# A change to a kernel

A Trainium2 kernel in Tile. Each change is traced through the code before it is run; then its result is given, and at the end why.

## The inputs

From the reference program:

~~~python
D_MODEL = 1024
BATCH = 1
SEQ = 2048
DEPTH = 1
DEC_BATCH = 8
DEC_SEQ = 1
PAST_LEN = 16384
PAGE_SIZE = 128
D_MIX = D_MODEL
C_CONV = D_MIX // 2
CONV_WIDTH = 31
DN_HEADS = 4
DN_DK = (D_MIX - C_CONV) // DN_HEADS
DN_DV = DN_DK
DN_QK = DN_HEADS * DN_DK
DN_V = DN_HEADS * DN_DV
QKV_COLS = 2 * DN_QK + DN_V
SHORT_CONV = 4
DN_CHUNK = 64
N_MEM = 256
MEM_HEADS = 4
MEM_HD = D_MODEL // MEM_HEADS
D_FF = -(-8 * D_MODEL // (3 * 256)) * 256
O_GLU_A = 0
O_GLU_B = C_CONV
O_QKV = 2 * C_CONV
O_Z = O_QKV + QKV_COLS
O_BETA = O_Z + DN_V
O_DECAY = O_BETA + DN_HEADS
IN_COLS = O_DECAY + DN_HEADS
kernel_name = 'hymba_conformer_gdn_memxattn_step'
~~~

The reference program's inputs, by name, type and shape:

~~~text
x_prompt: float32 [1, 2048, 1024]
x_sample: float32 [8, 1, 1024]
mem_prompt: float32 [1, 256, 1024]
cache_conv: float32 [1, 8, 30, 512]
state_short_conv: float32 [1, 8, 3, 1536]
state_delta: float32 [1, 8, 4, 128, 128]
cache_mem_k: float32 [1, 8, 256, 4, 256]
cache_mem_v: float32 [1, 8, 256, 4, 256]
norm_mix: float32 [1, 1024]
w_in: float32 [1, 1024, 3080]
conv_w: float32 [1, 31, 512]
conv_b: float32 [1, 512]
conv_ln_g: float32 [1, 512]
conv_ln_b: float32 [1, 512]
sc_w: float32 [1, 4, 1536]
a_log: float32 [1, 4]
dt_bias: float32 [1, 4]
dn_norm: float32 [1, 128]
w_out: float32 [1, 1024, 1024]
norm_mem_q: float32 [1, 1024]
norm_mem_kv: float32 [1, 1024]
w_mq: float32 [1, 1024, 1024]
w_mk: float32 [1, 1024, 1024]
w_mv: float32 [1, 1024, 1024]
w_mo: float32 [1, 1024, 1024]
norm_ffn: float32 [1, 1024]
w_gate: float32 [1, 1024, 2816]
w_up: float32 [1, 1024, 2816]
w_down: float32 [1, 2816, 1024]
norm_f: float32 [1024]
~~~

## The kernel

This version passes the check below. Parts that the changes do not touch are left out, as marked.

~~~python
from contextlib import ExitStack
import concourse.bass as bass
import concourse.tile as tile
from concourse import mybir
from concourse.masks import make_identity
from concourse._compat import with_exitstack
F32 = mybir.dt.float32
F32R = mybir.dt.float32r
AF = mybir.ActivationFunctionType
ALU = mybir.AluOpType
AX = mybir.AxisListType
P = 128
D = 1024
KC = D // P
SEQ = 2048
TB = 512
NB = SEQ // TB
NT = TB // P
DEC = 8
CC = 512
CW = 31
H = 4
# ... lines 23 to 25 left out
NM = 256
MH = 4
MD = 256
DFF = 2816
NF = DFF // P
O_QKV = 1024
# ... lines 32 to 34 left out
SLACK = 2000.0
# ... lines 36 to 38 left out
)
PAIRS = [(b, b + 1) for b in range(0, NB, 2)]
NG = NF // 2
NW = 6
# ... lines 43 to 48 stand in the diff
KA = 5
NPA = 5
DSL = 1000.0
NSL = 300.0
NRAW = 4
class Clock:
    def __init__(self):
        self.at = {"pe": 0.0, "act": 0.0, "dve": 0.0, "pool": 0.0, "sp": 0.0, "dma": 0.0}
# ... lines 57 to 59 left out
        self.held = set()
    def when(self, aps):
        return max([self.ready.get(a.name, 0.0) for a in aps], default=0.0)
    def bank_free(self, tag):
        names, n = self.ring.get(tag, []), self.nbank[tag]
        if len(names) < n:
            return 0.0
        last = names[-n]
        return self.used[last] + 60 if last in self.used and last not in self.held else float("inf")
    def run(self, eng, ns, ins, out, lat=70.0):
        t = max(self.at[eng], self.when(ins), self.ready.get("free " + out.name, 0.0))
        self.at[eng] = t + ns
# ... lines 72 to 109 left out
class Sched:
# ... lines 111 to 114 left out
        self.room = {}
# ... lines 116 to 119 left out
    def add(self, gen, slack=-20.0, first=False):
        lane = [gen, self.vt, gen.__name__, slack]
        self.lanes.insert(0 if first else len(self.lanes), lane)
        return lane
# ... lines 124 to 136 left out
    def tick(self):
        if self.busy:
            return
        self.busy = True
        for lane in list(self.lanes):
            while lane[0] is not None and self.due(lane[1], lane[3]):
                try:
                    w = next(lane[0])
                    if isinstance(w, (int, float)):
                        w = self.vt + max(w, 1.0)
                    elif not (isinstance(w, (tuple, list)) or callable(w)):
                        w = [w]
                    lane[1] = w
                except StopIteration:
                    lane[0] = None
                    self.lanes.remove(lane)
                if isinstance(lane[1], tuple) and lane[1][0] == "dve":
                    break
        self.busy = False
    def wait(self, until):
# ... lines 157 to 163 left out
    def until(self, cond, why):
        t0 = self.vt
        while not cond():
            assert not self.busy
            self.hook()
            self.tick()
            if not cond():
                self.clock.at["pe"] += 50.0
                if self.vt > t0 + 2e6:
                    raise RuntimeError(why)
    def finish(self, *lanes):
        for lane in lanes:
            self.until(lambda: lane[0] is None, "finish " + lane[2])
# ... lines 177 to 182 left out
def hybrid_step(ctx: ExitStack, tc: tile.TileContext, i: dict, o: list):
    nc = tc.nc
    C = Clock()
    V, A, G = Engine(nc.vector, "dve", C), Engine(nc.scalar, "act", C), Engine(nc.gpsimd, "pool", C)
    GS = nc.gpsimd
    S = Sched(C)
    def dma(out, in_, after=0.0):
        nc.sync.dma_start(out=out, in_=in_)
        n = 4
        for x in out.shape:
            n *= x
        C.at["sp"] = max(C.at["sp"] + 60, C.when([in_]), after)
        C.at["dma"] = max(C.at["dma"], C.at["sp"] + 1100) + max(n / 360.0, 60.0)
        C.ready[out.name] = max(C.ready.get(out.name, 0.0), C.at["dma"] + 1650)
        C.used[in_.name] = max(C.used.get(in_.name, 0.0), C.at["dma"])
    def mm(out, lhsT, rhs, start, stop, skip=False):
        n = elems(rhs)
        four = lhsT.dtype == F32 or n < 256
        S.wait(max(C.when([lhsT, rhs]), C.ready.get("free " + out.name, 0.0) if start else 0.0))
        nc.tensor.matmul(out, lhsT, rhs, start=start, stop=stop)
        C.run("pe", 3 + max(n, 64) * (4 if four else 1) / 2.4, [lhsT, rhs], out, 90.0)
    def transpose(out, in_, identity):
        S.wait(max(C.when([in_]), C.ready.get("free " + out.name, 0.0)))
        nc.tensor.transpose(out, in_, identity)
        C.run("pe", 110.0, [in_], out, 90.0)
    cst = ctx.enter_context(tc.tile_pool(name="cst", bufs=1))
    sm = ctx.enter_context(tc.tile_pool(name="sm", bufs=2))
    wpool = ctx.enter_context(tc.tile_pool(name="wpool", bufs=NW))
    rpool = ctx.enter_context(tc.tile_pool(name="rpool", bufs=NRAW))
    t2pool = ctx.enter_context(tc.tile_pool(name="t2pool", bufs=NT2))
    cpool = ctx.enter_context(tc.tile_pool(name="cpool", bufs=2))
    apool = ctx.enter_context(tc.tile_pool(name="apool", bufs=NACT))
    psum = ctx.enter_context(tc.tile_pool(name="psum", bufs=1, space=bass.MemoryType.PSUM))
    dram = ctx.enter_context(tc.tile_pool(name="dram", bufs=1, space=bass.MemoryType.DRAM))
# ... lines 217 to 221 left out
    live = {"t2": set(), "act": set()}
    S.room = {"t2": lambda: NT2 - len(live["t2"]), "act": lambda: NACT - len(live["act"])}
    def t2(name, shape=(P, TB), dt=F32):
        n = 1
        for x in shape[1:]:
            n *= x
        t = t2pool.tile([P, W2], dt, tag="t2", name=nm(name))
        live["t2"].add(t.name)
        assert len(live["t2"]) <= NT2, sorted(live["t2"])
        v = t[: shape[0], :n]
        if len(shape) == 3:
            v = v.rearrange("p (a b) -> p a b", a=shape[1])
        return v
    def act(name):
        t = apool.tile([P, 2, TB + DEC], F32R, tag="act", name=nm(name))
        live["act"].add(t.name)
        assert len(live["act"]) <= NACT, sorted(live["act"])
        return t
    def drop(*tiles):
        for t in tiles:
            kind = "t2" if t.name in live["t2"] else "act"
            live[kind].remove(t.name)
    def need(kind, n):
        S.until(lambda: S.room[kind]() >= n, "need " + kind)
    def ps(name, tag="s", shape=(P, TB)):
        n = 1
        for x in shape[1:]:
            n *= x
        t = psum.tile([P, 512], F32, tag=tag, name=nm(name), bufs=C.nbank[tag])
        v = t[: shape[0], :n]
        at = C.bank_free(tag)
        C.ready["free " + v.name] = 0.0 if at == float("inf") else at
        C.ring.setdefault(tag, []).append(v.name)
        if len(shape) == 3:
            v = v.rearrange("p (a b) -> p a b", a=shape[1])
        elif len(shape) == 4:
            v = v.rearrange("p (a b c) -> p a b c", a=shape[1], b=shape[2])
        return v
    def small(name, shape, tag=None, bufs=None, dt=F32):
        return sm.tile(list(shape), dt, tag=tag or name, name=nm(name), bufs=bufs)
    def const(name, shape, dt=F32):
        return cst.tile(list(shape), dt, tag=name, name=name)
# ... lines 264 to 270 left out
    vcol_at, rows = {}, 0
# ... lines 272 to 279 left out
    ident = const("ident", [P, P])
# ... lines 281 to 286 left out
    def vcol(name, k):
        return vcol_t[:, vcol_at[name] + k : vcol_at[name] + k + 1]
    def vcols(name, n):
        return vcol_t[:, vcol_at[name] : vcol_at[name] + n]
    plan = []
    def cols(w, c0):
        for half in range(2):
            plan.append((w, "c", c0, half))
    def rows_(w, r0s, c0, wd=TB):
        for r in r0s:
            plan.append((w, "r", r, c0))
    CAT = [4, 5, 6, 7, 0, 1, 2, 3]
    STEPS = ("h0", "h1", "h2", "z0", "h3", "z1", "g0", "g1", "z2", "g2", "g3", "z3")
    for pair in PAIRS:
        for st in STEPS:
            k = int(st[1])
            if st[0] == "h":
                at = [O_QKV // P + g + k for g in (H, 0, 2 * H)]
# ... lines 305 to 310 left out
            elif st[0] == "z":
                cols("w_in", O_Z // P + k)
            else:
                cols("w_in", CC // P + k)
                cols("w_in", k)
# ... lines 316 to 321 stand in the diff
                for m in range(2):
                    plan.append((w, "q", m, tuple(order[4 * half : 4 * half + 4])))
        else:
            rows_(w, order, 0)
        for m in range(2 if dec else 4, KC):
            for half in range(2):
                plan.append((w, "q", m, tuple(order[4 * half : 4 * half + 4])))
    def gate_up_plan(f):
        cols("w_gate", f)
        cols("w_up", f)
# ... lines 332 to 343 stand in the diff
            if g + 1 < NG:
                gate_up_plan(2 * g + 2)
            if pair != PAIRS[-1] or g < NG - 2:
# ... lines 347 to 352 stand in the diff
            self.raw, self.done, self.tiles = {}, {}, {}
            self.limit = len(plan)
            self.pool_lo = True
        def load(self):
            j = self.ld
# ... lines 358 to 377 stand in the diff
            j = self.sp
            r = self.raw.pop(j)
# ... lines 380 to 386 stand in the diff
            self.tiles[j] = t
            self.sp += 1
        def pump(self):
            while self.ld < min(len(plan), self.limit) and self.ld < self.sp + NRAW:
# ... lines 391 to 395 left out
        def get(self, *key):
            j = self.gt
            assert plan[j] == key, (plan[j], key)
            self.pump()
            if self.sp <= j and self.sp >= self.fr + NW:
                S.until(lambda: self.sp < self.fr + NW, "weight slots")
            while self.sp <= j:
                if self.ld <= self.sp:
                    self.load()
                assert self.sp < self.fr + NW, "weight slots"
                self.split()
            self.gt += 1
            return self.tiles.pop(j)
        def free(self, n):
            self.fr += n
            self.pump()
    convs, chains = [], []
    ws = WS()
    S.hook = ws.pump
    def tick():
        ws.pump()
        S.tick()
    def get_cols(w, c0):
        return [ws.get(w, "c", c0, half) for half in range(2)]
    def wk(wt, part, kc):
        return wt[kc // 4][:, part, (kc % 4) * P : (kc % 4 + 1) * P]
    def split_ps(src, dst_hi, dst_lo, scale=None):
        if scale is None:
            A.activation(out=dst_hi, in_=src, func=AF.Copy)
            V.tensor_tensor(out=dst_lo, in0=src, in1=dst_hi.bitcast(F32), op=ALU.subtract)
        else:
            A.activation(out=dst_hi, in_=src, func=AF.Copy, scale=scale)
            V.scalar_tensor_tensor(out=dst_lo, in0=src, scalar=scale, in1=dst_hi.bitcast(F32), op0=ALU.mult, op1=ALU.subtract)
# ... lines 429 to 433 left out
        return [(pts[0], 0, TB)], None
    def pm(name, shape=(P, TB), more=()):
        tags = ["mm", *more]
        if not any(c[0] is not None for c in convs):
# ... lines 438 to 443 stand in the diff
        spans = spans_of(dec) if dec else [(0, TB)]
        more = ["s"] if dec and ("late" not in src or "rsb" in src) else []
        pts = [pm(name, (P, hi - lo), more) for lo, hi in spans]
        for n_, k in enumerate(ks):
            if k not in src:
                S.until(lambda: k in src, "operand " + name)
            three(pts, wk(wt, 0, first + n_), wk(wt, 1, first + n_), src[k], spans, n_ == 0, n_ == len(ks) - 1)
            tick()
        ws.free(free)
        return parts(pts, dec)
    def three(pts, wh, wl, x, spans, first, last):
        for w_, part in ((wh, 0), (wh, 1), (wl, 0)):
            for pt, (lo, hi) in zip(pts, spans):
                mm(pt, w_, x[:, part, lo:hi], first and w_ is wh and part == 0, last and w_ is wl)
    def square(x, n=TB):
        j = t2("sqj")[:, :n]
        A.activation(out=j, in_=x, func=AF.Square, scale=1.0 / 32.0)
# ... lines 461 to 465 left out
        pt = ps("pss", shape=(P, nt))
# ... lines 467 to 471 left out
        V.tensor_scalar(out=m, in0=pt, scalar1=1e-6, scalar2=None, op0=ALU.add)
        r = small("rs1", [P, nt], bufs=3)
        G.tensor_tensor(out=r, in0=m, in1=ex[:, 8 : 8 + nt], op=ALU.pow)
# ... lines 475 to 481 left out
        V.tensor_tensor(out=dg, in0=bc(ident, 1, [P, nt, P]), in1=bc(r, 2, [P, nt, P]), op=ALU.mult)
        yield dg
        yield ("ps", "s")
        pb = ps("prs", shape=(P, n))
        mm(pb, ones, dg.rearrange("p t j -> p (t j)"), True, True)
        drop(dg)
        A.activation(out=rb_, in_=pb, func=AF.Copy)
# ... lines 489 to 492 left out
    def norm_raw(xs, gain, res, keep, split=True, rows_too=False, adder=None, spare=RES):
        acc = None
        for k, (ok, x) in enumerate(xs):
            yield ok
            x = x()
            yield x
# ... lines 499 to 505 stand in the diff
            if not keep:
                drop(x)
            if acc is None:
# ... lines 509 to 516 left out
    def norm_in(b, res, go=1):
        xs = []
# ... lines 519 to 568 left out
        V.tensor_scalar(out=m[:n, :], in0=pc[:n, :], scalar1=scale, scalar2=eps, op0=ALU.mult, op1=ALU.add)
        r = small("tbr", [P, 1], bufs=1)
        G.tensor_tensor(out=r[:n, :], in0=m[:n, :], in1=ex[:n, 8:9], op=ALU.pow)
        dg = small("tbd", [64, 64], bufs=1)
        V.tensor_scalar(out=dg[:n, :n], in0=ident[:n, :n], scalar1=r[:n, :], scalar2=None, op0=ALU.mult)
# ... lines 574 to 578 left out
    xd = const("xd", [P, KC, DEC])
    def dec_norm(gain, h):
        sq = small("dsq", [P, KC, DEC], bufs=1)
        V.tensor_tensor(out=sq, in0=xd, in1=xd, op=ALU.mult)
        yield sq
        pb = yield from tiny_bcast_rsqrt([sq[:, k, :] for k in range(KC)], DEC, 1, 1.0 / D, 1e-6, "dn")
        V.tensor_tensor(out=h, in0=xd, in1=bc(pb, 1, [P, KC, DEC]), op=ALU.mult)
        V.tensor_tensor(out=h, in0=h, in1=bc(vcols(gain, KC), 2, [P, KC, DEC]), op=ALU.mult)
    def ride1(h, a):
        hi, lo = a[:, 0, TB : TB + DEC], a[:, 1, TB : TB + DEC]
        V.tensor_copy(out=hi, in_=h)
        V.tensor_tensor(out=lo, in0=h, in1=hi.bitcast(F32), op=ALU.subtract)
    def dec_ride(h, hT):
        for kc in range(KC):
            ride1(h[:, kc, :], hT[kc])
    def dec_split(h, hd):
        n = h.shape[1]
        V.tensor_copy(out=hd[:, :n, 0:DEC], in_=h)
        V.tensor_tensor(out=hd[:, :n, DEC:16], in0=h, in1=hd[:, :n, 0:DEC].bitcast(F32), op=ALU.subtract)
    hd_mix = const("hd_mix", [P, KC, 16], F32R)
# ... lines 599 to 605 stand in the diff
        dma(xd, i["xsT"])
        yield xd
        yield from dec_norm("norm_mix", hdn)
        dec_split(hdn, hd_mix)
        hdn_ready.append(1)
# ... lines 611 to 613 left out
        for kc in range(KC):
            mm(pb_, hd_mix[:, kc, 0:DEC], wbd[:, kc, :], kc == 0, False)
            mm(pb_, hd_mix[:, kc, DEC:16], wbd[:, kc, :], False, kc == KC - 1)
        V.tensor_copy(out=bd_dec, in_=pb_)
# ... lines 618 to 622 left out
        V.scalar_tensor_tensor(out=nx, in0=x, scalar=-1.0, in1=x, op0=ALU.mult, op1=ALU.min)
        e = s_("e")
        A.activation(out=e, in_=nx, func=AF.Exp)
        den = s_("den")
        V.tensor_scalar(out=den, in0=e, scalar1=2.0, scalar2=None, op0=ALU.add)
        V.reciprocal(out=den, in_=den)
        s = s_("s")
        V.tensor_tensor(out=s, in0=e, in1=den, op=ALU.mult)
        s2 = s_("s2")
        V.tensor_tensor(out=s2, in0=s, in1=s, op=ALU.mult)
        q = s_("q")
        V.tensor_scalar(out=q, in0=s2, scalar1=1.0 / 17.0, scalar2=None, op0=ALU.mult)
        for k in (15, 13, 11, 9, 7, 5, 3):
            V.scalar_tensor_tensor(out=q, in0=q, scalar=1.0 / k, in1=s2, op0=ALU.add, op1=ALU.mult)
        V.scalar_tensor_tensor(out=q, in0=q, scalar=1.0, in1=s, op0=ALU.add, op1=ALU.mult)
        rl = s_("rl")
        V.tensor_scalar(out=rl, in0=x, scalar1=0.0, scalar2=None, op0=ALU.max)
        V.scalar_tensor_tensor(out=q, in0=q, scalar=2.0, in1=rl, op0=ALU.mult, op1=ALU.add)
# ... lines 641 to 643 left out
        V.tensor_tensor(out=out, in0=q, in1=nb_, op=ALU.mult)
# ... lines 645 to 650 left out
        A.activation(out=u, in_=pdec[:, 4:8, :], func=AF.Sigmoid)
        bdd = small("bdd", [DEC, 8], bufs=1)
        V.tensor_tensor(out=bdd, in0=bd_dec[:, 0:8], in1=bd_dec[:, 8:16], op=ALU.add)
        eb = small("eb", [DEC, 8], bufs=1)
        A.activation(out=eb[:, 4:8], in_=bdd[:, 0:4], func=AF.Sigmoid)
        V.tensor_tensor(out=u, in0=u, in1=pdec[:, 0:4, :], op=ALU.mult)
# ... lines 657 to 679 left out
        V.tensor_tensor(out=t_, in0=u, in1=cw[:, :, CW - 1 : CW].broadcast_to([P, 4, DEC]), op=ALU.mult)
        V.tensor_tensor(out=c, in0=c, in1=t_, op=ALU.add)
        V.tensor_tensor(out=c, in0=c, in1=bc(vcols("conv_b", 4), 2, [P, 4, DEC]), op=ALU.add)
        yield c
        yield ("ps", "s")
        pm = ps("pm", shape=(P, DEC))
# ... lines 686 to 688 left out
        V.tensor_scalar(out=mean, in0=pm, scalar1=1.0 / CC, scalar2=None, op0=ALU.mult)
        V.tensor_tensor(out=c, in0=c, in1=bc(mean, 1, [P, 4, DEC]), op=ALU.subtract)
        V.tensor_tensor(out=t_, in0=c, in1=c, op=ALU.mult)
        yield t_
        pb_ = yield from tiny_bcast_rsqrt([t_[:, k, :] for k in range(4)], DEC, 4, 1.0 / CC, 1e-5, "ln")
        V.tensor_tensor(out=c, in0=c, in1=bc(pb_, 1, [P, 4, DEC]), op=ALU.mult)
        V.tensor_tensor(out=c, in0=c, in1=bc(vcols("conv_ln_g", 4), 2, [P, 4, DEC]), op=ALU.mult)
        V.tensor_tensor(out=c, in0=c, in1=bc(vcols("conv_ln_b", 4), 2, [P, 4, DEC]), op=ALU.add)
        A.activation(out=c, in_=c, func=AF.Silu)
        V.tensor_copy(out=hcat[:, 0:4, :], in_=c)
# ... lines 699 to 701 left out
        pr = t2("pr2", (P, 12, 24))
# ... lines 703 to 705 left out
        V.tensor_tensor(out=prv, in0=prv, in1=bc(scw[:, :, 0:3], 2, [P, 12, DEC, 3]), op=ALU.mult)
        V.tensor_reduce(out=qkv, in_=pr.rearrange("p c (b t) -> p c b t", t=3), op=ALU.add, axis=AX.X)
# ... lines 708 to 974 left out
    def dn_front(h, b, sc, prev, out):
# ... lines 976 to 1067 left out
        W = t2("W", (P, NT, P))
# ... lines 1069 to 1076 left out
        for s in LEV:
# ... lines 1078 to 1100 left out
            W = t2("W", (P, NT, P))
# ... lines 1102 to 1105 left out
    def dn_chain(h, b, f, sc, prev, out):
# ... lines 1107 to 1164 left out
        V.scalar_tensor_tensor(out=zs, in0=pt, scalar=vcol("dn_norm", 0), in1=zs, op0=ALU.mult, op1=ALU.mult)
        dma(catT[4 + h][:, b * TB : (b + 1) * TB], zs)
        drop(osc, zs)
        cat_done.add((h, b))
    def conv_tail(k, sg):
# ... lines 1170 to 1188 stand in the diff
        yield lambda: cat is None or len(cat) == KC
        for k in range(KC):
            yield ("t2", 1 + RES)
            xs.append(t2("x"))
# ... lines 1193 to 1260 left out
    uT = [dram.tile([P, HALO + SEQ], F32, tag=f"uT{k}", name=f"uT{k}") for k in range(4)]
    cvT = dram.tile([4, P, SEQ], F32, tag="cvT", name="cvT")
    catc = dram.tile([4, P, SEQ], F32, tag="catc", name="catc")
    catT = [catc[k] for k in range(4)] + [dram.tile([P, SEQ], F32, tag=f"catT{k}", name=f"catT{k}") for k in range(4, 8)]
# ... lines 1265 to 1272 stand in the diff
    zw = [dram.tile([32, 2064], F32, tag=f"zw{k}", name=f"zw{k}") for k in range(NZ)]
    zt_ = [dram.tile([32, 2064], F32, tag=f"zt{k}", name=f"zt{k}") for k in range(NZ)]
    qdd = dram.tile([DEC, D], F32, tag="qdd", name="qdd")
    zt = t2("zt", (P, 516))
# ... lines 1277 to 1288 left out
    def before(d, b, h):
        return d.get((b - 1, h) if b % 2 else (b + 1, h - 1) if h else (b - 1, H - 1))
    def first_items(items, hT):
        pts = [ps("hd", tag="mm") for _ in items]
        wts = [[], [], []]
# ... lines 1294 to 1305 left out
    def q_then(ch):
        def then(b, pts, dp):
            if b == DEC_A:
                V.tensor_copy(out=pdec[:, 8 + ch, :], in_=dp)
            short_conv(pts, hTs[b], ch, b)
        return then
    def z_then(k):
        def then(b, pts, dp):
            if b == DEC_A:
                V.tensor_copy(out=pdec[:, 20 + k, :], in_=dp)
            need("t2", 1)
            zs = t2("zs")
            evac(zs, pts, hTs[b], AF.Silu)
            dma(zd[k, b], zs)
            drop(zs)
            zdone.add((k, b))
        return then
    def glub_then(k):
        def then(b, pts, dp):
            if b == DEC_A:
                V.tensor_copy(out=pdec[:, 4 + k, :], in_=dp)
            need("t2", 1)
            sg = sgs_[b] = t2("sg")
            evac(sg, pts, hTs[b], AF.Sigmoid)
            G.tensor_tensor(out=sg, in0=sg, in1=hTs[b]["rsb"], op=ALU.mult)
        return then
    def glua_then(k):
        def then(b, pts, dp):
            if b == DEC_A:
                V.tensor_copy(out=pdec[:, k, :], in_=dp)
            sg = sgs_.pop(b)
            for pt, lo, hi in pts:
                V.tensor_tensor(out=sg[:, lo:hi], in0=pt, in1=sg[:, lo:hi], op=ALU.mult)
            dma(uT[k][:, HALO + b * TB : HALO + (b + 1) * TB], sg)
            udone.add((k, b))
            if b == NB - 1:
                S.add(conv_tail(k, sg))
            else:
                drop(sg)
# ... lines 1345 to 1347 left out
    for pair in PAIRS:
# ... lines 1349 to 1351 left out
        for st in STEPS:
# ... lines 1353 to 1392 left out
            else:
                for name, c0, then in items:
                    wt = get_cols("w_in", c0)
# ... lines 1396 to 1406 left out
        for b in pair:
            S.until(lambda: "beta" in scs_[b], "scalars")
            drop(hTs[b]["rsb"])
    dma(o[3], halo)
    cat = {}
# ... lines 1412 to 1417 stand in the diff
            for kc in range(KC):
                wt = ws.get(w, "r", kc, hf * TB)
                for mt in range(2):
                    mh, ml = mT[kc][:, 0, mt * P : (mt + 1) * P], mT[kc][:, 1, mt * P : (mt + 1) * P]
                    mm(pts[mt], mh, wt[:, 0, :], kc == 0, False)
# ... lines 1423 to 1425 left out
                ws.free(1)
            for mt in range(2):
                need("t2", 2)
                kv = t2("kv")
                S.until(lambda: "rs" in mT, "mem norm")
# ... lines 1431 to 1442 stand in the diff
            V.tensor_tensor(out=xs[m][:, lo:hi], in0=pt, in1=xs[m][:, lo:hi], op=ALU.add)
        if dp is not None:
            V.tensor_tensor(out=xd[:, m, :], in0=dp, in1=xd[:, m, :], op=ALU.add)
    def square_gemm(w, src, order, xs, done, dec, apart):
        n0 = 2 if dec else 4
# ... lines 1448 to 1456 left out
        for n_, kc in enumerate(order):
            if not dec:
                wt = ws.get(w, "r", kc, 0)
            elif n_ % 4 == 0:
                wts = [ws.get(w, "q", m, tuple(order[n_ : n_ + 4])) for m in range(n0)]
            S.until(lambda: kc in src, "operand " + w)
            for m in range(n0):
                t_, at = (wts[m], n_ % 4) if dec else (wt, m)
                wh, wl = t_[:, 0, at * P : (at + 1) * P], t_[:, 1, at * P : (at + 1) * P]
# ... lines 1466 to 1473 left out
            elif n_ % 4 == 3:
                ws.free(n0)
        for m in range(n0, KC):
            wt = [ws.get(w, "q", m, tuple(order[4 * half : 4 * half + 4])) for half in range(2)]
            add_x(xs(), m, *gemm_cols("rg", wt, src, dec, order))
# ... lines 1479 to 1494 stand in the diff
        for b in range(DEC):
            for hf in range(2):
                yield ("t2", 3 + RES)
                qb = t2("qb")
                dma(qb, qdd[b, hf * TB : (hf + 1) * TB].partition_broadcast(P))
# ... lines 1500 to 1502 left out
                for mc in range(2):
                    kt = kts[mc]
# ... lines 1505 to 1517 left out
        mx = small("mxd", [32, 1], bufs=1)
# ... lines 1519 to 1521 left out
        sd = small("sd", [32, 1], bufs=1)
# ... lines 1523 to 1532 left out
        for mc in range(2):
            GS.memset(pbs[mc].bitcast(F32), 0.0)
            src = pp[:, mc, :].rearrange("p (b h) -> p b h", h=MH)
            for l in range(2):
                first = pbs[mc][:, 0:504].rearrange("p (b x) -> p b x", x=72)
                last = pbs[mc][:, 504:512].unsqueeze(1)
                for v, sv in ((first, src[:, 0:7, :]), (last, src[:, 7:8, :])):
                    hi = v[:, :, 0:MH]
# ... lines 1541 to 1545 left out
        for hf in range(2):
            yield ("ps", "o")
            po = ps("podd", tag="o", shape=(64, TB))
            for b in range(DEC):
                for mc in range(2):
                    yield ("t2", 3 + RES)
                    vt, vh, vl = t2("vtd"), t2("vth", dt=F32R), t2("vtl", dt=F32R)
# ... lines 1553 to 1563 left out
            pr = t2("pvr", (64, TB))
# ... lines 1565 to 1568 left out
            for k in range(4):
                transpose(pt[:, k, :], pr[:, k * P : (k + 1) * P], ident[:64, :64])
            for k in range(4):
                own = pt[:, k, :].rearrange("p (b l h) -> p b l h", l=2, h=MH)[:, :, :, 2 * hf + k // 2]
# ... lines 1573 to 1655 stand in the diff
            [(lambda k=k: k in done, lambda k=k: xs[k]) for k in range(KC)], None, res, True, split=False, rows_too=True,
            spare=0,
        )
# ... lines 1659 to 1702 left out
    def dec_end():
        sq = small("dsq", [P, KC, DEC], bufs=1)
        V.tensor_tensor(out=sq, in0=xd, in1=xd, op=ALU.mult)
        yield sq
        pb_ = yield from tiny_bcast_rsqrt([sq[:, k, :] for k in range(KC)], DEC, 1, 1.0 / D, 1e-6, "fn")
        h = hdn
# ... lines 1709 to 1715 stand in the diff
        S.add(norm_q(lambda: xt_.get(b), done, hq))
        if b == 0:
            S.until(lambda: ldm[0] is None, "decode mixer")
        square_gemm("w_out", cat, CAT, lambda: xt_.get(b), done, b == 0,
            lambda: all((k, b) in cat_done for k in [*range(H), "c"]))
# ... lines 1721 to 1757 stand in the diff
        for k in range(KC):
            yield lambda: k < NACT - 2 * KC or mo_done
            yield ("act", 1)
            a = act("hT")
            split_ps(xs[k], a[:, 0, :TB], a[:, 1, :TB], scale=vcol("norm_ffn", k))
# ... lines 1763 to 1864 left out
    dec_lanes = {}
# ... lines 1866 to 1869 left out
    for pair in PAIRS:
        hf, xs = {b: {"late": True} for b in pair}, {}
# ... lines 1872 to 1888 left out
def lay_out(inp):
    import numpy as np
    inp = {k: np.asarray(v) for k, v in inp.items()}
    out = {
# ... lines 1893 to 1899 stand in the diff
        return w.reshape(2, 4, P, w.shape[1] // P, P).transpose(3, 0, 2, 1, 4).reshape(w.shape[1] // P, 2, P, TB)
    def chan(a):
        a = a.reshape(a.shape[:-1] + (a.shape[-1] // P, P))
        return np.moveaxis(a, (-1, -2), (0, 1))
    out["xT"] = inp["x_prompt"][0].T.reshape(KC, P, SEQ)
    out["memT"] = inp["mem_prompt"][0].T.reshape(KC, P, NM)
    out["xsT"] = chan(inp["x_sample"][:, 0])
    out["cacheT"] = chan(inp["cache_conv"][0].reshape(2, 4 * (CW - 1), CC)).transpose(2, 0, 1, 3)
    out["stT"] = chan(inp["state_short_conv"][0].reshape(DEC * (SC - 1), QKV))
    out["cwT"] = chan(inp["conv_w"][0])
    out["scT"] = chan(inp["sc_w"][0])
# ... lines 1911 to 1918 stand in the diff
def lay_back(r):
    import numpy as np
    def rows(a):
# ... lines 1922 to 1927 left out
def kernel(**inputs):
# ... lines 1929 to 1937 left out
    for k, shape in enumerate(_OUTS):
        outs.append(nc.dram_tensor(f"out_{k}_dram", shape, F32, kind="ExternalOutput").ap())
# ... lines 1940 to 1943 left out
~~~

## The check

Each version is built for the chip and then run in the instruction-level simulator with its race detector on. The run must end, and the outputs must be finite and agree with the reference within bounds. A version can fail by a data race, a semaphore race, a deadlock, NaN or inf, wrong values, a read of memory that it has not written, or a refusal by the build. The simulator fills memory that was never written with NaN and refuses most reads of bytes that still belong to an earlier tile. Tile gives a tile its slot at its first write; tiles of one tag take their slots in the order in which the code first writes them, while other ready work may be reordered; a deadlock over slots is found when the kernel is built.

## Change 1, to the kernel above

~~~diff
--- before.py
+++ after.py
@@ -43,6 +43,8 @@
 NT2 = 28
 NACT = 22
 DEC_A = 1
+DEC_Q = 1
+DEC_O = 2
 RES = 5
 NAHEAD = 3
 NFR = 3
@@ -316,6 +318,12 @@
     for w in ("w_mk", "w_mv"):
         for hf in range(2):
             rows_(w, range(KC), hf * TB)
+    for dh in range(2):
+        for hp in range(2):
+            rows_("w_mqT", range(4 * hp, 4 * hp + 4), dh * TB)
+    for h in range(MH):
+        for dh in range(2):
+            rows_("w_mo", range(2 * h, 2 * h + 2), dh * TB)
     def square_plan(w, order, dec):
         if dec:
             for half in range(2):
@@ -332,12 +340,15 @@
     for pair in PAIRS:
         for b in pair:
             square_plan("w_out", CAT, b == 0)
-            for h in range(MH):
-                for c in range(2):
-                    cols("w_mq", 2 * h + c)
-                plan.append(("kT", "k", h, 0))
-                plan.append(("v", "v", h, 0))
-            square_plan("w_mo", list(range(KC)), b == 2)
+            for hp in range(2):
+                rows_("wk", range(KC), hp * TB)
+            if b == DEC_Q:
+                for hf in range(2):
+                    rows_("w_mq", range(KC), hf * TB)
+            square_plan("vp", list(range(KC)), False)
+            if b == DEC_O:
+                for hf in range(2):
+                    rows_("w_mo", range(KC), hf * TB)
         gate_up_plan(0)
         for g in range(NG):
             gate_up_plan(2 * g + 1)
@@ -347,6 +358,7 @@
                 plan.extend(("w_down", "d", g, j) for j in range(KC // 2))
         if pair == PAIRS[-1]:
             plan.extend(("w_down", "d", g, j) for _ in pair for g in (NG - 2, NG - 1) for j in range(KC // 2))
+    wsrc = dict(i)
     class WS:
         def __init__(self):
             self.ld = self.sp = self.gt = self.fr = 0
@@ -358,20 +370,17 @@
             w, kind, a, b_ = plan[j]
             r = rpool.tile([P, TB], F32, tag="raw", name=nm("raw"))
             fr = self.done.get(j - NRAW, 0.0)
+            src = wsrc[w]
             if kind == "c":
-                dma(r, i[w][a, b_], fr)
+                dma(r, src[a, b_], fr)
             elif kind == "q":
                 k0 = b_[0]
-                src = i[w][0, k0 * P : (k0 + 4) * P, a * P : (a + 1) * P].rearrange("(k p) c -> p k c", p=P)
+                src = src[0, k0 * P : (k0 + 4) * P, a * P : (a + 1) * P].rearrange("(k p) c -> p k c", p=P)
                 dma(r.rearrange("p (k c) -> p k c", k=4), src, fr)
             elif kind == "d":
-                dma(r, i[w][a, b_], fr)
-            elif kind == "r":
-                dma(r, i[w][0, a * P : (a + 1) * P, b_ : b_ + TB], fr)
-            elif kind == "k":
-                dma(r.rearrange("p (c m) -> p c m", c=2), kTd[2 * a : 2 * a + 2].rearrange("c p m -> p c m"))
+                dma(r, src[a, b_], fr)
             else:
-                dma(r.rearrange("p (c e) -> p c e", c=2), vd[:, a * MD : (a + 1) * MD].rearrange("(c p) e -> p c e", p=P))
+                dma(r, src[0, a * P : (a + 1) * P, b_ : b_ + TB], fr)
             self.raw[j] = r
             self.ld += 1
         def split(self):
@@ -380,7 +389,10 @@
             t = wpool.tile([P, 2, TB], F32R, tag="w", name=nm("w"))
             n = TB
             A.activation(out=t[:, 0, :n], in_=r[:, :n], func=AF.Copy)
-            eng = G if (self.pool_lo or any(c[0] is not None for c in convs)) and j > 9 else V
+            if self.pool_lo is None:
+                eng = G if max(C.at["pool"], S.vt) + 600 < max(C.at["dve"], S.vt) else V
+            else:
+                eng = G if (self.pool_lo or any(c[0] is not None for c in convs)) and j > 9 else V
             self.done[j] = 0.0
             eng.tensor_tensor(out=t[:, 1, :n], in0=r[:, :n], in1=t[:, 0, :n].bitcast(F32), op=ALU.subtract)
             self.done[j] = C.ready[t.name]
@@ -438,6 +450,9 @@
             tags.append("cv")
         if not any(c[0] is not None for c in chains):
             tags.append("o")
+        free_at = lambda: min(C.bank_free(t) for t in tags)
+        if free_at() == float("inf"):
+            S.until(lambda: free_at() < float("inf"), "bank")
         free = {t: max(C.bank_free(t), S.vt) for t in tags}
         return ps(name, min(tags, key=lambda t: free[t]), shape)
     def gemm_cols(name, wt, src, dec=False, ks=range(KC), free=2, first=0):
@@ -499,7 +514,7 @@
             if split:
                 yield ("act", 1)
                 a = act("hT")
-                split_ps(x, a[:, 0, :TB], a[:, 1, :TB], scale=vcol(gain, k))
+                split_ps(x, a[:, 0, :TB], a[:, 1, :TB], scale=None if gain is None else vcol(gain, k))
                 res[k] = a
             yield ("t2", 1 + spare)
             j = square(x)
@@ -599,7 +614,6 @@
     hcat = const("hcat", [P, KC, DEC])
     pdec = const("pdec", [P, 24, DEC])
     bd_dec = const("bd_dec", [DEC, 16])
-    qdec = const("qdec", [P, KC, DEC])
     hdn = const("hdn", [P, KC, DEC])
     hdn_ready = []
     def dec_start():
@@ -1170,19 +1184,24 @@
         yield sg
         dma(o[2][k], sg[:, TB - (CW - 1) :])
         drop(sg)
-    def mem_kt(kv, hf, mt):
+    def mem_t(kv, hf, mt, res):
+        for h in (2 * hf, 2 * hf + 1):
+            if mt == 0:
+                yield ("act", 1)
+                res[h] = act("kvT")
         yield kv
-        yield ("t2", 1)
         yield ("ps", "s")
         pt = ps("pkt", shape=(P, 4, P))
         for k in range(4):
             transpose(pt[:, k, :], kv[:, k * P : (k + 1) * P], ident)
-        kt = t2("kt", (P, 4, P))
-        V.tensor_copy(out=kt, in_=pt)
-        dma(kTd[hf * 4 : hf * 4 + 4, :, mt * P : (mt + 1) * P].rearrange("c p m -> p c m"), kt)
-        drop(kv, kt)
-        ktn.append(1)
-    ktn, kv_done, act_keep, fronts = [], [], [0], []
+        drop(kv)
+        yield lambda: 2 * hf + 1 in res
+        for hh in range(2):
+            a = res[2 * hf + hh]
+            hi, lo = (a[:, l, :TB].rearrange("p (c m) -> p c m", c=2)[:, :, mt * P : (mt + 1) * P] for l in range(2))
+            split_ps(pt[:, 2 * hh : 2 * hh + 2, :], hi, lo)
+        res["n"] = res.get("n", 0) + 1
+    kv_done, act_keep, fronts = [], [0], []
     xt_ = {}
     def load_x(b, cat=None):
         xs = []
@@ -1265,8 +1284,8 @@
     qkvd = {(ch, b): dram.tile([P, TB], F32, tag=f"q{ch}_{b}", name=f"q{ch}_{b}") for ch in range(12) for b in range(NB)}
     zd = {(h, b): dram.tile([P, TB], F32, tag=f"z{h}_{b}", name=f"z{h}_{b}") for h in range(H) for b in range(NB)}
     udone, cat_done, sdone, zdone = set(), set(), set(), set()
-    kTd = dram.tile([8, P, NM], F32, tag="kTd", name="kTd")
-    vd = dram.tile([NM, D], F32, tag="vd", name="vd")
+    wsrc["wk"] = dram.tile([1, D, D], F32, tag="wk", name="wk")
+    wsrc["vp"] = dram.tile([1, D, D], F32, tag="vp", name="vp")
     gcd = [dram.tile([NT, H, P], F32, tag=f"gcd{k}", name=f"gcd{k}") for k in range(NB)]
     NZ = 3
     zl = [dram.tile([32, 2064], F32, tag=f"zl{k}", name=f"zl{k}") for k in range(NZ)]
@@ -1412,6 +1431,7 @@
     S.add(cat_prep(0, cat))
     S.add(load_x(0, cat))
     S.until(lambda: KC - 1 in mT, "mem norm")
+    kvT = [{}, {}]
     for wi, w in enumerate(("w_mk", "w_mv")):
         for hf in range(2):
             pts = [ps("mkv", tag="mm") for mt in range(2)]
@@ -1431,12 +1451,49 @@
                 A.activation(out=kv, in_=pts[mt], func=AF.Copy, scale=mT["rs"][:, mt : mt + 1])
                 dst = o[5 + wi][0, 0].rearrange("m h e -> m (h e)")
                 dma(dst[mt * P : (mt + 1) * P, hf * TB : (hf + 1) * TB], kv)
-                if wi:
-                    dma(vd[mt * P : (mt + 1) * P, hf * TB : (hf + 1) * TB], kv)
-                    drop(kv)
-                else:
-                    S.add(mem_kt(kv, hf, mt), SLACK)
+                S.add(mem_t(kv, hf, mt, kvT[wi]), SLACK)
     drop(*[mT["tile", j] for j in range(KC // 2)])
+    ws.pool_lo = None
+    def joined(dst, rows, c0, pt, scale=None):
+        need("t2", 1)
+        y = t2("jn")
+        if scale is None:
+            A.activation(out=y, in_=pt, func=AF.Copy)
+        else:
+            A.activation(out=y, in_=pt, func=AF.Copy, scale=scale)
+        dma(dst[0, rows * P : (rows + 1) * P, c0 : c0 + TB], y)
+        drop(y)
+    S.until(lambda: kvT[0].get("n") == 4, "keys")
+    for dh in range(2):
+        for hp in range(2):
+            wts = [ws.get("w_mqT", "r", e, dh * TB) for e in range(4 * hp, 4 * hp + 4)]
+            for k in range(4):
+                pt = pm("wk")
+                for hh in range(2):
+                    for c in range(2):
+                        w_ = wts[2 * hh + c]
+                        wh, wl = (w_[:, l, k * P : (k + 1) * P] for l in range(2))
+                        three([pt[:, hh * NM : (hh + 1) * NM]], wh, wl, kvT[0][2 * hp + hh], [(c * NM, (c + 1) * NM)], c == 0, c == 1)
+                    tick()
+                joined(wsrc["wk"], 4 * dh + k, hp * TB, pt, vcol("norm_mem_q", 4 * dh + k))
+            ws.free(4)
+    drop(*[kvT[0][h] for h in range(MH)])
+    S.until(lambda: kvT[1].get("n") == 4, "values")
+    for h in range(MH):
+        for dh in range(2):
+            wts = [ws.get("w_mo", "r", 2 * h + c, dh * TB) for c in range(2)]
+            for mc in range(2):
+                pt = pm("vp")
+                for c in range(2):
+                    vh, vl = (kvT[1][h][:, l, c * NM + mc * P : c * NM + (mc + 1) * P] for l in range(2))
+                    wh, wl = (wts[c][:, l, :] for l in range(2))
+                    mm(pt, vh, wh, c == 0, False)
+                    mm(pt, vh, wl, False, False)
+                    mm(pt, vl, wh, False, c == 1)
+                    tick()
+                joined(wsrc["vp"], 2 * h + mc, dh * TB, pt)
+            ws.free(2)
+        drop(kvT[1][h])
     ws.pool_lo = False
     def add_x(xs, m, pts, dp):
         for pt, lo, hi in pts:
@@ -1479,16 +1536,42 @@
             done.add(m)
         drop(*[src[kc] for kc in order])
     od = hcat
+    sel2 = const("sel2", [16, DEC])
+    V.tensor_tensor(out=sel2, in0=ident[:16, 0:DEC], in1=ident[:16, DEC:16], op=ALU.add)
+    def dec_rows(w, hd, then):
+        for hf in range(2):
+            pt = pm("dr", (16, TB))
+            for kc in range(KC):
+                wt = ws.get(w, "r", kc, hf * TB)
+                mm(pt, hd[:, kc, :], wt[:, 0, :], kc == 0, False)
+                mm(pt, hd[:, kc, :], wt[:, 1, :], False, kc == KC - 1)
+                tick()
+                ws.free(1)
+            need("t2", 1)
+            r = t2("dr", (16, TB))
+            A.activation(out=r, in_=pt, func=AF.Copy)
+            S.add(then(hf, r))
+    def dec_q(hf, r):
+        yield r
+        yield ("ps", "s")
+        pt = ps("dq", shape=(DEC, TB))
+        mm(pt, sel2, r, True, True)
+        V.tensor_copy(out=r[:DEC], in_=pt)
+        dma(qdd[:, hf * TB : (hf + 1) * TB], r[:DEC])
+        drop(r)
+        qdn.append(1)
+    def dec_o(hf, r):
+        yield r
+        yield ("ps", "s")
+        pt = ps("dx", shape=(P, 4, DEC))
+        for k in range(4):
+            mm(pt[:, k, :], r[:, k * P : (k + 1) * P], sel2, True, True)
+        V.tensor_tensor(out=xd[:, 4 * hf : 4 * hf + 4, :], in0=pt, in1=xd[:, 4 * hf : 4 * hf + 4, :], op=ALU.add)
+        drop(r)
+        odn.append(1)
+    qdn, odn = [], []
     def dec_attend():
-        yield ("t2", 1 + RES)
-        yield ("ps", "s")
-        pq = ps("pqd", shape=(64, P))
-        transpose(pq, qdec.rearrange("p k b -> p (k b)"), ident)
-        qr = t2("qr", (64, P))
-        V.tensor_copy(out=qr, in_=pq)
-        for k in range(KC):
-            dma(qdd[:, k * P : (k + 1) * P], qr[k * DEC : (k + 1) * DEC, :])
-        drop(qr)
+        yield lambda: len(qdn) == 2
         scs = small("scs", [P, 2, DEC, MH], bufs=1)
         ck = i["cache_mem_k"][0].rearrange("b m h e -> b m (h e)")
         cv = i["cache_mem_v"][0].rearrange("b m h e -> b m (h e)")
@@ -1573,83 +1656,50 @@
                 V.tensor_reduce(out=od[:, hf * 4 + k, :], in_=own, op=ALU.add, axis=AX.X)
             drop(pr)
         drop(*pbs)
-    def soft(h, qt, kt, rs):
-        prs = []
-        for t2_ in range(2):
-            yield ("t2", 1)
-            yield ("ps", "s")
-            pt = ps("sc", shape=(P, 2, NM))
-            for tt in range(2):
-                t = 2 * t2_ + tt
-                for c in range(2):
-                    qh, ql = qt[c][:, 0, t * P : (t + 1) * P], qt[c][:, 1, t * P : (t + 1) * P]
-                    kh, kl = kt[:, 0, c * NM : (c + 1) * NM], kt[:, 1, c * NM : (c + 1) * NM]
-                    mm(pt[:, tt, :], qh, kh, c == 0, False)
-                    mm(pt[:, tt, :], qh, kl, False, False)
-                    mm(pt[:, tt, :], ql, kh, False, c == 1)
+    def soft(hp, pts, prs, hq, pT):
+        yield lambda: "rs16" in hq
+        rs, nrs = hq["rs16"], hq["nrs16"]
+        for t in range(NT):
+            pt = pts[t]
+            yield pt
             mx = small("mx", [P, 2], bufs=4)
             V.tensor_reduce(out=mx, in_=pt, op=ALU.max, axis=AX.X)
-            V.scalar_tensor_tensor(
-                out=mx, in0=mx, scalar=-1.0, in1=rs[:, 2 * t2_ : 2 * t2_ + 2], op0=ALU.mult, op1=ALU.mult
-            )
-            pr = t2("pr", (P, 2, NM))
+            V.tensor_scalar(out=mx, in0=mx, scalar1=nrs[:, t : t + 1], scalar2=None, op0=ALU.mult)
+            pr = prs[t]
             sd = small("sdm", [P, 2], bufs=4)
-            yield mx
-            for tt in range(2):
+            for hh in range(2):
                 A.activation(
-                    out=pr[:, tt, :], in_=pt[:, tt, :], func=AF.Exp, scale=rs[:, 2 * t2_ + tt : 2 * t2_ + tt + 1],
-                    bias=mx[:, tt : tt + 1], accum_out=sd[:, tt : tt + 1],
+                    out=pr[:, hh, :], in_=pt[:, hh, :], func=AF.Exp, scale=rs[:, t : t + 1], bias=mx[:, hh : hh + 1],
+                    accum_out=sd[:, hh : hh + 1],
                 )
-            yield [pr, sd]
+            C.held.remove(pt.name)
             V.reciprocal(out=sd, in_=sd)
-            for tt in range(2):
-                V.tensor_scalar(out=pr[:, tt, :], in0=pr[:, tt, :], scalar1=sd[:, tt : tt + 1], scalar2=None, op0=ALU.mult)
-            prs.append(pr)
-            yield 1
-        drop(*qt)
-        pts = [act("pT"), act("pT")]
+            for hh in range(2):
+                V.tensor_scalar(out=pr[:, hh, :], in0=pr[:, hh, :], scalar1=sd[:, hh : hh + 1], scalar2=None, op0=ALU.mult)
         yield prs
-        for mc in range(2):
-            yield ("ps", "s")
-            pt = ps("ppt")
-            for t in range(NT):
-                transpose(pt[:, t * P : (t + 1) * P], prs[t // 2][:, t % 2, mc * P : (mc + 1) * P], ident)
-            split_ps(pt, pts[mc][:, 0, :TB], pts[mc][:, 1, :TB])
+        for hh in range(2):
+            for mc in range(2):
+                yield ("act", 1)
+                a = act("pT")
+                yield ("ps", "s")
+                pt = ps("ppt")
+                for t in range(NT):
+                    transpose(pt[:, t * P : (t + 1) * P], prs[t][:, hh, mc * P : (mc + 1) * P], ident)
+                split_ps(pt, a[:, 0, :TB], a[:, 1, :TB])
+                pT[4 * hp + 2 * hh + mc] = a
+                yield 1
         drop(*prs)
-        return pts
-    def attend(h, qt, kt, vt, hq, oT, dec):
-        yield qt + [kt]
-        yield lambda: "rs16" in hq
-        pts = yield from soft(h, qt, kt, hq["rs16"])
-        yield pts + [vt]
-        for c in range(2):
-            yield ("act", 1)
-            a = act("oT")
-            yield ("ps", "s")
-            pt = ps("ov", tag="s")
-            for mc in range(2):
-                vh = vt[:, 0, mc * MD + c * P : mc * MD + (c + 1) * P]
-                vl = vt[:, 1, mc * MD + c * P : mc * MD + (c + 1) * P]
-                mm(pt, vh, pts[mc][:, 0, :TB], mc == 0, False)
-                mm(pt, vh, pts[mc][:, 1, :TB], False, False)
-                mm(pt, vl, pts[mc][:, 0, :TB], False, mc == 1)
-            split_ps(pt, a[:, 0, :TB], a[:, 1, :TB])
-            if dec:
-                ride1(od[:, 2 * h + c, :], a)
-            oT[2 * h + c] = a
-            yield 1
-        drop(*pts)
-        ws.free(2)
     def norm_res(xs, done, gain, res, rows_too, split=True):
         yield from norm_raw(
             [(lambda k=k: k in done, lambda k=k: xs()[k]) for k in range(KC)], gain, res, True, split, rows_too,
             spare=0,
         )
     def norm_q(xs, done, res):
-        yield from norm_res(xs, done, "norm_mem_q", res, False)
-        r = small("rs16", [P, NT])
-        V.tensor_scalar(out=r, in0=res["rs"], scalar1=1.0 / 16.0, scalar2=None, op0=ALU.mult)
-        res["rs16"] = r
+        yield from norm_res(xs, done, None, res, False)
+        for name, f in (("nrs16", -1.0 / 16.0), ("rs16", 1.0 / 16.0)):
+            r = small(name, [P, NT])
+            V.tensor_scalar(out=r, in0=res["rs"], scalar1=f, scalar2=None, op0=ALU.mult)
+            res[name] = r
     def finish_x(b, xs, done):
         res = {}
         yield from norm_raw(
@@ -1709,7 +1759,6 @@
         V.tensor_tensor(out=h, in0=xd, in1=bc(pb_, 1, [P, KC, DEC]), op=ALU.mult)
         V.tensor_tensor(out=h, in0=h, in1=bc(vcols("norm_f", KC), 2, [P, KC, DEC]), op=ALU.mult)
         dma(o[1], h)
-    NW_ATT = 1
     def att_phase(b, cat):
         done = set()
         hq = {}
@@ -1721,37 +1770,48 @@
         xs = xt_[b]
         if b == 0:
             dec_lanes["q"] = S.add(dec_norm("norm_mem_q", hdn))
-        ride = b == NW_ATT
-        S.until(lambda: KC - 1 in hq, "norm")
-        if ride:
-            S.finish(dec_lanes["q"])
-            dec_ride(hdn, hq)
         if b == 2:
             S.finish(dec_lanes["a"])
-        oT, att, qts = {}, [], {}
-        def q_then(h, c, pts, dp):
-            if ride:
-                V.tensor_copy(out=qdec[:, 2 * h + c, :], in_=dp)
-            S.until(lambda: S.room["act"]() >= 1 + 2 * len([l for l in att if l[0] is not None]), "need act")
-            a = qts[h, c] = act("qT")
-            for pt, lo, hi in pts:
-                split_ps(pt, a[:, 0, lo:hi], a[:, 1, lo:hi])
-        for h in range(MH):
-            for c in range(2):
-                q_then(h, c, *gemm_cols("mq", get_cols("w_mq", 2 * h + c), hq, ride))
-            kt = ws.get("kT", "k", h, 0)
-            vt = ws.get("v", "v", h, 0)
-            att.append(S.add(attend(h, [qts[h, 0], qts[h, 1]], kt, vt, hq, oT, b == 2)))
+        pT = {}
+        for hp in range(2):
+            need("t2", NT)
+            prs = [t2("pr", (P, 2, NM)) for _ in range(NT)]
+            pts = []
+            for kc in range(KC):
+                wt = ws.get("wk", "r", kc, hp * TB)
+                S.until(lambda: kc in hq, "operand scores")
+                for t in range(NT):
+                    if kc == 0:
+                        if t == NT - 1 and any(c[0] is not None for c in (*convs, *chains)):
+                            S.until(lambda: "rs16" in hq, "norm before the last bank")
+                            pts.append(pm("sc", (P, 2, NM), ["s"]))
+                        else:
+                            pts.append(pm("sc", (P, 2, NM)))
+                        C.held.add(pts[t].name)
+                    xh, xl = (hq[kc][:, l, t * P : (t + 1) * P] for l in range(2))
+                    out = pts[t].rearrange("p h m -> p (h m)")
+                    mm(out, xh, wt[:, 0, :], kc == 0, False)
+                    mm(out, xh, wt[:, 1, :], False, False)
+                    mm(out, xl, wt[:, 0, :], False, kc == KC - 1)
+                    tick()
+                ws.free(1)
+            S.add(soft(hp, pts, prs, hq, pT))
         drop(*[hq[kc] for kc in range(KC)])
-        if ride:
+        if b == DEC_Q:
+            S.finish(dec_lanes["q"])
+            dec_split(hdn, hd_mix)
+            dec_rows("w_mq", hd_mix, dec_q)
             dec_lanes["a"] = S.add(dec_attend(), SLACK)
             chains.append(dec_lanes["a"])
-        return xs, oT
-    def out_phase(b, xs, oT, h, split):
+        return xs, pT
+    def out_phase(b, xs, pT, h, split):
         done = set()
         S.add(norm_res(lambda: xs, done, "norm_ffn", h, True, split))
-        square_gemm("w_mo", oT, list(range(KC)), lambda: xs, done, b == 2, lambda: True)
-        if b == 2:
+        square_gemm("vp", pT, list(range(KC)), lambda: xs, done, False, lambda: True)
+        if b == DEC_O:
+            dec_split(od, hd_mix)
+            dec_rows("w_mo", hd_mix, dec_o)
+            S.until(lambda: len(odn) == 2, "decode residual")
             dec_lanes["f"] = S.add(dec_norm("norm_ffn", hdn))
     def split_later(xs, oT, mo_done, h):
         yield lambda: len(oT) == KC
@@ -1893,7 +1953,7 @@
         k: inp[k]
         for k in (
             "cache_conv", "state_short_conv", "state_delta", "cache_mem_k", "cache_mem_v", "a_log", "dt_bias", "w_mk", "w_mv",
-            "w_out", "w_mo",
+            "w_out", "w_mo", "w_mq",
         )
     }
     def col_tiles(w):
@@ -1911,8 +1971,9 @@
     out["vec"] = np.concatenate([inp[n].reshape(-1, P).T for n, _ in VEC], axis=1)
     out["w_bd"] = inp["w_in"][0][:, O_BD : O_BD + 8].reshape(KC, P, 8).transpose(1, 0, 2)
     out["w_in"] = col_tiles(inp["w_in"][0][:, :O_BD])
-    for k in ("w_mq", "w_gate", "w_up"):
+    for k in ("w_gate", "w_up"):
         out[k] = col_tiles(inp[k][0])
+    out["w_mqT"] = inp["w_mq"].transpose(0, 2, 1)
     wd = inp["w_down"][0].reshape(NG, 2, P, KC // 2, 2, P)
     out["w_down"] = wd.transpose(0, 3, 2, 4, 1, 5).reshape(NG, KC // 2, P, TB)
     return {k: np.ascontiguousarray(v) for k, v in out.items()}
~~~

### Trace

1. Hunks in order.
- `DEC_Q = 1`, `DEC_O = 2`.
- Plan: 16 `w_mqT` and 16 `w_mo` row tiles. Each block gets 16 `wk` tiles and a `vp` square plan, plus decode rows at b=1 and b=2.
- `load` reads `wsrc[w]`; kinds `k` and `v` go.
- `split` picks G or V when `pool_lo is None`.
- `pm` stalls until a bank is free.
- `norm_raw` accepts `gain=None`; `qdec` goes.
- `mem_t`: transposes in bank `s`, split into `act` tiles `kvT`; `ktn` goes.
- DRAM tiles `wk` and `vp` [1,1024,1024] replace `kTd` and `vd`.
- Precompute loops and `joined` (tag `t2`).
- `sel2`, `dec_rows`, `dec_q`, `dec_o`.
- New `soft`, `norm_q`, `att_phase` (four held banks), `out_phase`.
- `lay_out`: raw `w_mq`, transposed `w_mqT`.

2. Can prefetch read `wk` or `vp` before `joined` writes them? `pump` loads while `self.ld < self.sp + NRAW`, and `get` asserts `self.sp < self.fr + NW`. Under those bounds `ld` is at most 10 entries ahead of `fr`; the rest of `pump` is left out. Between the last `w_mqT` entry and the first `wk` entry lie 16 `w_mo` and 16 `w_out` entries (4 + 6×2). Between the last `w_mo` entry and the first `vp` entry lie 16 `w_out` and 16 `wk` entries. Both gaps are 32, and every `joined` call precedes the `ws.free` of its group. The writes are therefore traced first and Tile draws the read-after-write waits on the DRAM tiles. Coverage: `wk` rows `4*dh+k` = 0..7 and `vp` rows `2*h+mc` = 0..7, each with both column halves, so all bytes are written.

3. Do plan and `get` keys agree? `w_mqT` runs dh, hp, e in both. `w_mo` runs h, dh, `2*h+c` in both. Per block the code takes `w_out`, `wk` (hp, kc), `w_mq` at b=1 inside `att_phase`, `vp`, then `w_mo` at b=2, which is the plan's order. At most 4 of 6 weight slots are held, and the frees (4, 2, 1) equal the gets.

4. Is the `kvT` layout right? Chunk k of `kv` is column `hf*512+k*128`: head `2*hf+k//2`, c = k%2. `pt[:, 2*hh:2*hh+2, :]` is [e, c, 128 m] and lands in `(c m)` at `mt*P`. For hf=1, mt=1, hh=1 this is head 3, columns 128:256 and 384:512. Four lanes give `n == 4` and fill 0:512; columns 512:520 are never read. The mt=1 lane can hold a bank while it waits on `2 * hf + 1 in res`, but the mt=0 lane allocates its tiles before it asks for any bank, so no cycle forms there.

5. Is `wk` the right product? lhsT is `w_mqT` row tile e = `4*hp+2*hh+c`, which equals 2h+c, with columns d = `dh*512+k*128`. rhs is `kvT[0][h][:, part, c*256:(c+1)*256]`. The result is [d, m] at column `hp*512+hh*256`, scaled per partition by `vcol("norm_mem_q", 4*dh+k)`. This replaces the gain dropped from `norm_q`.
Two groups share the bank. The Trainium skill, "PSUM — Partial Sum Buffer", states that a first-flag matmul clears the bank's written-bits but not its data, and warns against two groups open together. Here hh=0 stops at c=1 before hh=1 starts and is never added to again. `dec_o`'s four single-matmul groups close the same way.

6. Is `vp` right? lhsT is vT[e chunk c, m chunk mc], rhs is `w_mo` row `2*h+c`, and the output row tile is `2*h+mc`. `pT[4*hp+2*hh+mc]` has the same index, for example h=3, mc=1 gives 7. The three hi/lo terms are present, with start on the first and stop on the last.

7. Scores and softmax. lhsT `hq[kc][:, l, t*P:(t+1)*P]` is [d, token], rhs is [d, 512], and the output is 512 fp32, exactly one bank. Exp uses scale `rs[:, t]` and bias max × `nrs[:, t]`, both per token of tile t. `nrs16` is written before `rs16`, the key that `soft` waits on. Each `prs[t]` half is written by Exp before the multiply and the transposes. The removed `yield mx` and `yield [pr, sd]` only paced the tracing: the reduce→Exp→reciprocal chain consists of tile dependencies, and Tile also serializes VectorE and ScalarE on one bank.

8. Can held banks deadlock? `C.held` makes `bank_free` infinite until both Exp reads are traced, and `pm` now spins in `S.until`. At hp=1, t=0, a bank comes back once `soft(0)` passes t=0, which needs only `rs16`. The norm lane needs an `s` bank for that. Scores take `s` only after `S.until(lambda: "rs16" in hq, ...)`. If hp=1 holds an `s` bank, `soft(0)`'s transposes are delayed until `soft(1)` releases it, and that release asks for no bank. The counts `C.nbank` are left out; the code needs three banks outside `s` while a conv or chain is live, and four otherwise.

9. Pool room. `act` in the memory phase: 4 `mT` + 8 `cat` + 8 `kvT` = 20 of 22, and each allocation is behind `yield ("act", 1)`. In attention, 8 `hq` plus up to 4 `pT` are live, and `hq` is dropped after hp=1. `t2`: `need("t2", NT)` takes four tiles before the norm lane ends. Background lanes that ask with `+ RES` leave 5, so beside those alone one remains for `yield ("t2", 1 + spare)` with spare 0. That margin is thin, and the other holders are in left-out lines. At hp=1 `need` can wait for `drop(*prs)`.

10. Decode path. `S.finish(dec_lanes["q"])` precedes `dec_split(hdn, hd_mix)`, which writes all 16 columns. `pt` [16,512] holds hi·W in rows 0–7 and lo·W in rows 8–15. `sel2[p,b]` is 1 at p=b and p=b+8; both its inputs start at partition 0. `mm(pt, sel2, r)` has fp32 on both sides, K=16, and gives [8,512]. This goes to `qdd[b, d]`, the old layout, and `len(qdn) == 2` gates the reads. For b=2, `S.finish(dec_lanes["a"])` completes `od` before `dec_split(od, hd_mix)`. `dec_o` forms [128,8] per chunk `4*hf+k` and adds it to `xd` with a single PSUM input. `len(odn) == 2` gates `dec_norm("norm_ffn")`.

11. Legality and names. In `split`, GpSimd touches only SBUF tiles `r` and `t`. DMAs in `joined` and `dec_q` leave from SBUF. `w_mq` is now [1,D,D], which suits the `src[0, ...]` row load, and its column-tile use is gone. No printed line still reads `ktn`, `kTd`, `vd`, `qdec` or `NW_ATT`; the left-out lines cannot be checked. SBUF changes by `sel2` in and `qdec` out.

12. Weighing. No printed line gives a certain fault. The possible ones, in order, are a build-time stall on `t2` room or bank counts (steps 8 and 9), then a stale name in unseen code. The riskiest new access is the prefetch of DRAM `wk` and `vp`. It is closed by `self.ld < self.sp + NRAW` together with the 32-entry gap in the plan. The version is expected to pass.

Verdict before the run: it passes the check (chance of passing: 72 in 100).

### Result

The version passed the check. It also gave the right result on a Trainium2 chip.

## Why change 1 passed

A near version deadlocked:

~~~text
DeadlockException: Deadlock detected!
Tile w_2004_10741 (needed by I-10742, InstActivation from kernel.py::90) is waiting for a slot of tag 'w' of pool 'wpool' (bufs=6); all of that tag's slots are held by w_1971_10531, w_1973_10536, w_1979_10606, w_1981_10611, w_1987_10680, w_1989_10685.
Tile sc_1999_10722 (needed by I-10723, InstMatmult from kernel.py::204) is waiting for a slot of tag 'mm' of pool 'psum' (bufs=3); all of that tag's slots are held by sc_1991_10693, sc_1993_10699, sc_1994_10705.
[cut]
~~~

From that version to this one (the hunks that bear on the fault; 4 others are left out):

~~~diff
--- before.py
+++ after.py
@@ -451,4 +451,7 @@
         if not any(c[0] is not None for c in chains):
             tags.append("o")
+        free_at = lambda: min(C.bank_free(t) for t in tags)
+        if free_at() == float("inf"):
+            S.until(lambda: free_at() < float("inf"), "bank")
         free = {t: max(C.bank_free(t), S.vt) for t in tags}
         return ps(name, min(tags, key=lambda t: free[t]), shape)
@@ -1781,5 +1783,9 @@
                 for t in range(NT):
                     if kc == 0:
-                        pts.append(pm("sc", (P, 2, NM)))
+                        if t == NT - 1 and any(c[0] is not None for c in (*convs, *chains)):
+                            S.until(lambda: "rs16" in hq, "norm before the last bank")
+                            pts.append(pm("sc", (P, 2, NM), ["s"]))
+                        else:
+                            pts.append(pm("sc", (P, 2, NM)))
                         C.held.add(pts[t].name)
                     xh, xl = (hq[kc][:, l, t * P : (t + 1) * P] for l in range(2))
~~~

The weakest place is the score loop in `att_phase`. Its four `sc` tiles open at `kc == 0` and stay live through kc=7 and `soft`'s Exp. The message gives tag `mm` three slots, and `pm` offers `cv` only when no conv is live and `o` only when no chain is live.

In the near version all four tiles came from `pm("sc", (P, 2, NM))`, which chose `mm` even when it was fully held. `sc_1991_10693`, `sc_1993_10699` and `sc_1994_10705` held the slots, and `sc_1999_10722`, likely t=3, waited. Each weight tile is read by all four t, so the six `w` holders, likely kc=0..5, could not be released. `w_2004_10741`, likely kc=6, got no slot, so the three held banks never reached kc=7.

The rule comes from the message: a tile waits until a holder of its tag is released. That deadlock was found at build time, so no program reached a chip.

Here `if t == NT - 1 and any(...)` adds `["s"]` to the fourth tile's choices, after `S.until(lambda: "rs16" in hq, ...)`, so three `mm` slots suffice. `S.until(lambda: free_at() < float("inf"), "bank")` stops `pm` from taking a held bank. With `tags` fixed at `mm` alone, that wait could not supply a fourth bank (not run). The kernel before change 1 had the unguarded `pm`, but it took each `sc` tile from `s`.

The trace in hindsight. One sentence of step 11 is false: besides `sel2` in and `qdec` out, SBUF also gains the small tile `nrs16` in `norm_q`; the pass shows that it fits. Step 8 decided it: it found the `s` branch and the need for "three banks outside `s`", but left the count open. The near version's message gives `mm` bufs=3, exactly that need; with `cv` and `o` the case needing four is met too. Step 8 did not see that the six `w` slots close the cycle. Step 12 put a stall on `t2` room or bank counts first among the possible faults and called the `wk`/`vp` prefetch the riskiest new access; its numbers recount (10 ahead, gaps of 16+16=32), but the evidence points to the banks. Step 2 rested on the left-out part of `pump`, step 9 on left-out `mT`, `cat` and `t2` holders, and step 11 on unseen names. The pass settles those doubts.

To carry over. When a loop is reordered so that several PSUM accumulators stay open across one stream of weight tiles, count the open tiles against the slots of the tags available in the worst case. If the stream has more weight tiles than the ring has slots, one accumulator without a slot pins the weight ring, and the other accumulators cannot finish.
